# A change to a kernel

A Trainium2 kernel in Tile. Each change is traced through the code before it is run; then its result is given, and at the end why.

## The inputs

From the reference program:

~~~python
D_MODEL = 1024
BATCH = 1
SEQ = 256
DEPTH = 1
CHUNK = 64
N_META = 16
ATT_HEADS = 8
HEAD_DIM = 64
ATT_WIDTH = ATT_HEADS * HEAD_DIM
Q_BLOCK = 128
SSM_WIDTH = D_MODEL // 2
SSM_GROUP = 16
SSM_GROUPS = SSM_WIDTH // SSM_GROUP
SSM_STATE = 64
N_EXPERTS = 32
TOP_K = 4
D_EXPERT = D_MODEL
SWIGLU_LIMIT = 7.0
SWIGLU_ALPHA = 1.702
LN_EPS = 1e-5
DEEPNORM_ALPHA = (2.0 * DEPTH) ** 0.25
DEEPNORM_BETA = (8.0 * DEPTH) ** -0.25
Q_OFF = 0
K_OFF = Q_OFF + ATT_WIDTH
V_OFF = K_OFF + ATT_WIDTH
F_OFF = V_OFF + ATT_WIDTH
U_OFF = F_OFF + ATT_HEADS
GA_OFF = U_OFF + SSM_WIDTH
GB_OFF = GA_OFF + D_MODEL
IN_COLS = GB_OFF + D_MODEL
kernel_name = "hybrid_fox_s5_moe_deepnorm"
~~~

The reference program's inputs, by name, type and shape:

~~~text
x: float32 [1, 256, 1024]
meta: float32 [16, 1024]
ln_in_g: float32 [1024]
ln_in_b: float32 [1024]
w_in: float32 [1, 1024, 4104]
b_f: float32 [1, 8]
w_up_a: float32 [1, 512, 1024]
w_up_b: float32 [1, 512, 1024]
w_o: float32 [1, 1024, 1024]
ssm_a_re: float32 [1, 32, 64]
ssm_a_im: float32 [1, 32, 64]
ssm_log_dt: float32 [1, 32]
ssm_b_re: float32 [1, 32, 64, 16]
ssm_b_im: float32 [1, 32, 64, 16]
ssm_c_re: float32 [1, 32, 16, 64]
ssm_c_im: float32 [1, 32, 16, 64]
ssm_d: float32 [1, 32, 16]
w_glu: float32 [1, 512, 512]
b_glu: float32 [1, 512]
ln1_g: float32 [1, 1024]
ln1_b: float32 [1, 1024]
w_router: float32 [1, 1024, 32]
b_router: float32 [1, 32]
w_gate: float32 [1, 32, 1024, 1024]
b_gate: float32 [1, 32, 1024]
w_up: float32 [1, 32, 1024, 1024]
b_up: float32 [1, 32, 1024]
w_down: float32 [1, 32, 1024, 1024]
b_down: float32 [1, 32, 1024]
ln2_g: float32 [1, 1024]
ln2_b: float32 [1, 1024]
~~~

## The kernel

This version passes the check below. Parts that the changes do not touch are left out, as marked.

~~~python
import math
from contextlib import ExitStack
import concourse.bass as bass
import concourse.tile as tile
from concourse import mybir
from concourse.masks import make_identity
from concourse._compat import with_exitstack
F32 = mybir.dt.float32
F32R = mybir.dt.float32r
BF16 = mybir.dt.bfloat16
I32 = mybir.dt.int32
U32 = mybir.dt.uint32
AF = mybir.ActivationFunctionType
ALU = mybir.AluOpType
AX = mybir.AxisListType
PSUM = bass.MemoryType.PSUM
ENG = mybir.EngineType
P = 128
D = 1024
KD = D // P
SEQ = 256
NMETA = 16
T = SEQ + NMETA
NH = 8
DH = 64
NG = 32
NC_ = 16
NS = 64
NPAIR = NG // 2
NE = 32
NWA, NWB, NWC = 4, 7, 4
NLEV = 9
HP = 120
CH = T // 2
M0 = NMETA // 2
TOPK = 4
CAP = 64
EPS = 1e-5
ALPHA = 2.0 ** 0.25
MAGIC = 12582912.0
NEG = -3.0e38
V_OFF, F_OFF, U_OFF, GA_OFF, GB_OFF, IN_COLS = 1024, 1536, 1544, 2056, 3080, 4104
@with_exitstack
def hybrid_trunk_kernel(ctx: ExitStack, tc: tile.TileContext, x, meta, ln_in_g, ln_in_b, w_in, b_f,
                        w_up_a, w_up_b, w_o, a_re, a_im, log_dt, b_re, b_im, c_re, c_im, ssm_d,
                        w_glu, b_glu, ln1_g, ln1_b, w_router, b_router, w_gate, b_gate, w_up, b_up,
                        w_down, b_down, ln2_g, ln2_b, out, dbg=None):
    nc = tc.nc
    V, S, G, TE = nc.vector, nc.scalar, nc.gpsimd, nc.tensor
    def dump(name, ap):
        if dbg and name in dbg:
            nc.gpsimd.dma_start(dbg[name], ap)
    def bc(ap, axis, n):
        a = ap.unsqueeze(axis)
        shape = list(a.shape)
        shape[axis] = n
        return a.broadcast_to(shape)
    x2 = x.rearrange("b t d -> (b t) d")
    out2 = out.rearrange("b t d -> (b t) d")
    const = ctx.enter_context(tc.tile_pool(name="const", bufs=1))
    keep = ctx.enter_context(tc.tile_pool(name="keep", bufs=1))
    wA = ctx.enter_context(tc.tile_pool(name="wA", bufs=NWA))
    front, scan, att = ExitStack(), ExitStack(), ExitStack()
    ps = front.enter_context(tc.tile_pool(name="ps", bufs=6, space=PSUM))
    fk = ctx.enter_context(tc.tile_pool(name="fk", bufs=1, side="right"))
    sp = scan.enter_context(tc.tile_pool(name="sp", bufs=1, side="right"))
    psb = scan.enter_context(tc.tile_pool(name="psb", bufs=1, space=PSUM))
    ap_ = att.enter_context(tc.tile_pool(name="ap", bufs=1, side="right"))
    order = ExitStack()
    order.enter_context(tc.manual_schedule(engines={ENG.PE, ENG.SP}))
    def pst(cols, dt=F32, rows=P):
        t = ps.tile([P, 512], F32, name="ps", tag="ps")
        return t[:rows, :cols]
    xall = ap_.tile([P, 2, D], F32, name="xall", tag="pr1")
    xt = [xall[:, i] for i in range(2)]
    mt = ap_.tile([P, D], F32, name="mt", tag="pr0")
    ident = const.tile([P, P], F32, name="ident")
# ... lines 78 to 80 left out
    prow0 = sp.tile([P, P], F32, name="prow0", tag="y", bufs=1)
    prow = sp.tile([P, P], F32, name="prow")
    prow2 = sp.tile([P, P], F32, name="prow2", tag="ya", bufs=1)
    ldt = sp.tile([16, 2], F32, name="ldt")
    def slab(src, kt, parts=2):
        n = src.shape[1] // 2
        src = src.rearrange("(k p) n -> p k n", p=P)
        vs = []
        for i in range(2):
            v_ = wA.tile([P, 2048], F32, name="w", tag="w")[:, :kt * n].rearrange("p (k n) -> p k n", n=n)
            nc.sync.dma_start(v_, src[:, :, i * n:(i + 1) * n])
            vs.append(v_)
        return vs
    def wslice(c0):
        return slab(w_in[0, :, c0:c0 + 512], KD)
# ... lines 96 to 109 left out
    wf = sp.tile([P, KD, NH], F32, name="wf")
# ... lines 111 to 115 left out
    bt = [ap_.tile([P, NPAIR, NC_], F32, name=f"bt{i}", tag="pT", bufs=4) for i in range(2)]
    for t_, a in zip(bt, (b_re, b_im)):
        nc.sync.dma_start(t_, a.rearrange("l (j g) p c -> (l g p) j c", g=2))
    ctt = ap_.tile([P, 2, 4, NS], F32, name="ctt", tag="vmz")
# ... lines 120 to 123 left out
    wr = sp.tile([P, KD, NE], F32, name="wr")
    brow = sp.tile([1, NE], F32, name="brow")
    nc.sync.dma_start(wr, w_router[0].rearrange("(k p) n -> p k n", p=P))
    nc.sync.dma_start(brow, b_router)
    identb = ap_.tile([P, P], BF16, name="identb")
    identr = const.tile([P, P], F32R, name="identr")
    cmask = ap_.tile([P, P], BF16, name="cmask")
    ones = const.tile([P, T], F32, name="ones")
    warm = const.tile([P, 1], F32, name="warm")
    S.activation(warm, ident[:, 0:1], AF.Identity)
    S.copy(identr, ident)
    wfp = ap_.tile([P, KD, P], F32, name="wfp", tag="vn")
    bz = sp.tile([P, 4, 2, 224], F32, name="bz")
    qA = keep.tile([P, NH, SEQ], F32, name="qA", tag="gate0")
    kA = keep.tile([P, NH, T], F32, name="kA", tag="gate1")
    wrg = keep.tile([P, KD, NE], F32, name="wrg")
    rsum = keep.tile([P, 2 * NE], F32, name="rsum")
    iot = const.tile([P, CAP], F32, name="iot")
    ioe = const.tile([P, NE], F32, name="ioe")
    tri = const.tile([P, P], BF16, name="tri")
    onesb = const.tile([P, P], BF16, name="onesb")
    def rsqrt(y, v):
        r, n = v.shape
        ti = const.tile([P, 3], I32, name="nti", tag="nti", bufs=3)[:r, :n]
        t, p = (const.tile([P, 3], F32, name="nt", tag="nt", bufs=6)[:r, :n] for _ in range(2))
        V.tensor_single_scalar(ti, v.bitcast(I32), 1, ALU.logical_shift_right)
        V.tensor_scalar(y.bitcast(I32), ti, -1.0, float(0x5F3759DF), op0=ALU.mult, op1=ALU.add)
        for _ in range(2):
            V.tensor_mul(t, y, v)
            V.tensor_mul(t, t, y)
            V.tensor_scalar(p, t, 0.375, -1.25, op0=ALU.mult, op1=ALU.add)
            V.tensor_mul(p, p, t)
            V.scalar_tensor_tensor(y, p, 1.875, y, op0=ALU.add, op1=ALU.mult)
    def rsqrt_half(y, hv):
        ti = const.tile([P, 1], I32, name="nti1", tag="nti1", bufs=3)
        t = const.tile([P, 1], F32, name="nt1", tag="nt1", bufs=3)
        V.tensor_single_scalar(ti, hv.bitcast(I32), 1, ALU.logical_shift_right)
        V.tensor_scalar(y.bitcast(I32), ti, -1.0, float(0x5F3759DF - (1 << 22) - (1 << 31)),
                        op0=ALU.mult, op1=ALU.add)
        for _ in range(3):
            V.scalar_tensor_tensor(t, y, hv, y, op0=ALU.mult, op1=ALU.mult)
            V.scalar_tensor_tensor(y, t, -1.5, y, op0=ALU.add, op1=ALU.mult)
    def stats(src, mv, rows=P):
        st = const.tile([P, 2, 6], F32, name="st", tag="st", bufs=3)
        for c in range(2):
            V.bn_stats(st[:rows, c], src[:rows, c * 512:(c + 1) * 512])
        V.bn_aggr(mv[:rows], st[:rows])
    pcol0 = sp.tile([P, 16], F32, name="pcol0")
    pcol = keep.tile([P, NROW], F32, name="pcol")
    pcol2 = keep.tile([P, 16], F32, name="pcol2")
    hTh = fk.tile([P, KD, T], F32R, name="hTh", tag="hTh")
    hTl = fk.tile([P, KD, T], F32R, name="hTl", tag="hTl")
    def col(r, n=1):
        return pcol[:, r:r + n]
    def col2(r, n=1):
        return pcol2[:, r:r + n]
    def lo(eng, dst, full, hi):
        eng.tensor_sub(dst, full, hi.bitcast(F32))
    whs = fk.tile([P, 4, 512], F32R, name="whs", tag="whs")
    wls = fk.tile([P, 4, 512], F32R, name="wls", tag="wls")
    piece = [0]
    def halves(views, w=P, low=True, hi=()):
        out = []
        with tc.high_priority(offset=HP):
            for v_, eng in views:
# ... lines 189 to 192 left out
                if eng in hi:
                    V.tensor_copy(wh, v_)
                else:
                    S.copy(wh, v_)
                if low:
                    lo(eng, wl, v_, wh)
                out += [(wh[:, k], wl[:, k]) for k in range(nk)] if low else [(wh, wl)]
        return out
    def mm3(pt, lh, ll, rh, rl, first, last):
        TE.matmul(pt, lh, rh, start=first, stop=False)
        TE.matmul(pt, lh, rl, start=False, stop=False)
        TE.matmul(pt, ll, rh, start=False, stop=last)
    def project(w, j, n0, n1):
        v_ = w[j // 2][:, :, (j % 2) * P:(j % 2 + 1) * P]
        hl = halves([(v_[:, 0:4], V), (v_[:, 4:8], G)])
        pt = pst(n1 - n0)
        for k in range(KD):
            mm3(pt, *hl[k], hTh[:, k, n0:n1], hTl[:, k, n0:n1], k == 0, k == KD - 1)
        return pt
    uT = sp.tile([P, 4, T], F32, name="uT")
    def u_tile(j):
        S.copy(uT[:, j], project(wu, j, 0, T))
    rs3, nm3, va3 = (const.tile([P, 3], F32, name=n) for n in ("rs3", "nm3", "va3"))
    mv3 = const.tile([P, 3, 2], F32, name="mv3")
    with tc.manual_schedule(engines={ENG.DVE, ENG.Activation, ENG.Pool}):
# ... lines 218 to 242 left out
        for k in range(KD):
# ... lines 244 to 248 left out
            hf_ = sp.tile([P, T], F32, name="hf_", tag="p2", bufs=3)
            eng = G if k % 2 else V
            S.activation(hf_, pt, AF.Identity, scale=pcol0[:, k:k + 1], bias=pcol0[:, 8 + k:9 + k])
            if k % 2:
                G.tensor_scalar(hTh[:, k], hf_, 1.0, 1.0, op0=ALU.mult, op1=ALU.mult)
            else:
                V.tensor_copy(hTh[:, k], hf_)
            lo(eng, hTl[:, k], hf_, hTh[:, k])
        pt = pst(T)
# ... lines 258 to 277 left out
    def pt16(name):
        return sp.tile([P, NPAIR], F32, name=name)
    def texp(dst, src, tag):
        a, n, b = (pt16(f"{tag}{i}") for i in range(3))
        ni = sp.tile([P, NPAIR], I32, name=f"{tag}i")
# ... lines 283 to 303 left out
    pw2 = sp.tile([P, NLEV], F32, name="pw2")
    for i in range(NLEV):
        G.memset(pw2[:, i:i + 1], float(2 ** i))
    def reduce_2pi(dst, src, n):
        V.tensor_scalar(n, src, 1.0 / (2 * math.pi), MAGIC, op0=ALU.mult, op1=ALU.add)
        V.tensor_scalar_add(n, n, -MAGIC)
        V.scalar_tensor_tensor(dst, n, -C1, src, op0=ALU.mult, op1=ALU.add)
        V.scalar_tensor_tensor(dst, n, -C2, dst, op0=ALU.mult, op1=ALU.add)
        V.scalar_tensor_tensor(dst, n, -C3, dst, op0=ALU.mult, op1=ALU.add)
    reduce_2pi(hf, th, nn)
    NW = NLEV * NPAIR
    aw, nw, hw, h2, sn, cs = (sp.tile([P, NW], F32, name=n, tag=t_, bufs=b_) for n, t_, b_ in
# ... lines 316 to 324 left out
        V.scalar_tensor_tensor(sn, sn, c, h2, op0=ALU.add, op1=ALU.mult)
    V.scalar_tensor_tensor(sn, sn, 1.0, hw, op0=ALU.add, op1=ALU.mult)
    V.tensor_scalar_mul(cs, h2, -1.0 / f(14))
    for c in (1.0 / f(12), -1.0 / f(10), 1.0 / f(8), -1.0 / f(6), 1.0 / f(4), -1.0 / f(2)):
        V.scalar_tensor_tensor(cs, cs, c, h2, op0=ALU.add, op1=ALU.mult)
    V.tensor_scalar_add(cs, cs, 1.0)
    ew = sp.tile([P, 2, NW], F32, name="ew")
# ... lines 332 to 336 left out
    are, aim = col(R_ARE, 16), col(R_AIM, 16)
# ... lines 338 to 354 left out
    bb = sp.tile([P, 4, NPAIR, NC_], F32, name="bb")
    q1 = ap_.tile([P, NPAIR, NC_], F32, name="q1", tag="pT", bufs=4)
    q2 = ap_.tile([P, NPAIR, NC_], F32, name="q2", tag="pT", bufs=4)
# ... lines 358 to 364 left out
    msk = sp.tile([P, 2], F32, name="msk")
# ... lines 366 to 368 left out
    cT = [sp.tile([P, 512], F32, name=f"cT{i}") for i in range(2)]
    for i in range(2):
        cz = sp.tile([P, 4, 2, NS], F32, name="cz", tag="E", bufs=2)
        for g2 in range(2):
            V.tensor_scalar(cz[:, :, g2], ct[i], msk[:, g2:g2 + 1], 1.0 if i == 0 else -1.0,
                            op0=ALU.mult, op1=ALU.mult)
        pt = pst(512)
# ... lines 376 to 378 left out
    cL = [sp.tile([P, NPAIR, 32], F32, name=f"cL{i}") for i in range(2)]
    ct0, ct1 = (t_.rearrange("p (j c) -> p j c", c=32) for t_ in cT)
    for o, x0, x1, op in ((0, ct0, ct1, ALU.add), (1, ct1, ct0, ALU.subtract)):
        q3 = sp.tile([P, NPAIR, 32], F32, name="q3", tag="E", bufs=2)
# ... lines 383 to 386 left out
    E0 = sp.tile([P, 2, NPAIR, 16], F32, name="E0")
    def double(eng, E, n, m, lev, j0, nj):
        c0 = (lev + 1) * NPAIR + j0
        lc, ls = (bc(ew[:, i, c0:c0 + nj], 2, m).unsqueeze(1).broadcast_to([P, 2, nj, m]) for i in range(2))
        tmp = sp.tile([P, 512], F32, name="etmp", tag="etmp")[:, :2 * nj * m].rearrange("p (r j n) -> p r j n", r=2, j=nj)
        eng.tensor_mul(E[:, :, :, n:n + m], E[:, :, :, 0:m], lc)
        eng.tensor_mul(tmp, E[:, :, :, 0:m], ls)
        eng.tensor_sub(E[:, 0, :, n:n + m], E[:, 0, :, n:n + m], tmp[:, 1])
        eng.tensor_add(E[:, 1, :, n:n + m], E[:, 1, :, n:n + m], tmp[:, 0])
# ... lines 396 to 398 left out
    def tables(q):
        E = sp.tile([P, 2, 4, CH], F32, name="E", tag="E", bufs=2)
        j0 = 4 * q
        S.copy(E[:, :, :, 0:16], E0[:, :, j0:j0 + 4])
        n, lev = 16, 4
        while n < CH:
            m = min(n, CH - n)
            double(V, E, n, m, lev, j0, 4)
            n, lev = n + m, lev + 1
        Es[q] = E
    Ws, pys = {}, {}
    Ms = {}
    def scan_b(u):
# ... lines 412 to 416 left out
        bT = sp.tile([P, 4, 2, P], F32, name="bT", tag="bT", bufs=2)
# ... lines 418 to 432 left out
        if h == 1:
            M = sp.tile([P, P], F32, name="M", tag="M", bufs=2)
            S.copy(M, Ms[q])
            Ms[q] = M
        W = sp.tile([P, 2, 2, CH], F32, name="W", tag="p1", bufs=3)
        Ws[u] = W, bT
    def scan_u(u):
        q, h = u // 2, u % 2
        E, (W, bT) = Es[q], Ws[u]
        pb = psb.tile([P, 2, 512], F32, name="pb", tag="pb")
# ... lines 443 to 449 left out
        p2 = sp.tile([P, 2, 2, CH], F32, name="p2", tag="p2", bufs=3)
# ... lines 451 to 458 left out
        p2 = sp.tile([P, 2, 2, CH], F32, name="p2", tag="p2", bufs=3)
# ... lines 460 to 463 left out
    y2T = fk.tile([P, 4, SEQ], F32, name="y2T", tag="y2T", bufs=1)
    y2hl = keep.tile([P, 2, 4, SEQ], F32R, name="y2hl", tag="acc")
    y2h, y2l = y2hl[:, 0], y2hl[:, 1]
    def scan_out(u):
        q, h = u // 2, u % 2
        if h == 0:
            pys[q] = pst(SEQ)
        py = pys[q]
        W = Ws[u][0]
# ... lines 473 to 479 left out
        if h == 1:
            TE.matmul(py[:, :P], Ms[q], uT[:, q, NMETA::2], start=False, stop=True, skip_group_check=True)
            y = sp.tile([P, T], F32, name="y", tag="y", bufs=1)[:, :SEQ]
            ya = sp.tile([P, T], F32, name="ya", tag="ya", bufs=1)[:, :SEQ]
# ... lines 484 to 501 left out
    pt = pst(2 * NE)
# ... lines 503 to 510 left out
    pt = project([wfp], 0, 0, T)
    fx = sp.tile([P, T], F32, name="fx", tag="y", bufs=1)
    fa = sp.tile([P, T], F32, name="fa", tag="ya", bufs=1)
    Ft = ap_.tile([P, T], F32, name="Ft")
# ... lines 515 to 517 left out
    S.activation(fa, fa, AF.Ln, bias=1.0)
    V.scalar_tensor_tensor(fx, fx, 0.0, fa, op0=ALU.min, op1=ALU.subtract)
    V.tensor_tensor_scan(Ft, ones, fx, 0.0, ALU.mult, ALU.add)
    for par, (ba, b2) in enumerate(((64, 96), (0, 32))):
        with tc.issue_after(amark.ins):
            S.copy(kA[b2:b2 + NH, par::2], bc(ident[b2:b2 + NH, b2 + par:b2 + NH:2], 2, T))
            S.copy(qA[ba:ba + NH, par::2], bc(ident[ba:ba + NH, ba + par:ba + NH:2], 2, SEQ))
        S.mul(kA[ba:ba + NH, par::2], bc(Ft[ba:ba + NH], 1, 4), -1.0)
        S.copy(qA[b2:b2 + NH, par::2], bc(Ft[b2:b2 + NH, NMETA:], 1, 4))
    def k_tile(j):
        pt = project(wk, j, 0, T)
        S.copy(kA[0:64, 2 * j], pt[0:64])
        S.copy(kA[64:128, 2 * j + 1], pt[64:128])
    def q_tile(j):
        pt = project(wq, j, NMETA, T)
        S.mul(qA[0:64, 2 * j], pt[0:64], 0.125)
        S.mul(qA[64:128, 2 * j + 1], pt[64:128], 0.125)
    vT = ap_.tile([P, 4, T], F32, name="vT")
    def v_tile(j):
        S.copy(vT[:, j], project(wv, j, 0, T))
# ... lines 538 to 555 left out
    pr = [ap_.tile([P, NH, NMETA + (i + 1) * P], F32, name=f"pr{i}", tag=f"pr{i}") for i in range(2)]
    def scores(h):
        for i in range(2):
            n = NMETA + (i + 1) * P
            sc = pst(n)
            TE.matmul(sc, qA[:, h, i * P:(i + 1) * P], kA[:, h, :n], start=True, stop=False)
            TE.matmul(sc[:, n - P:], identb, cmask, start=False, stop=True)
            sm = ap_.tile([P, 3], F32, name="sm", tag="sm", bufs=4)
            V.reduce_max(sm[:, 0:1], sc, AX.X, negate=True)
            S.activation(pr[i][:, h], sc, AF.Exp, bias=sm[:, 0:1], accum_out=sm[:, 1:2])
            V.reciprocal(sm[:, 2:3], sm[:, 1:2])
            S.mul(pr[i][:, h], pr[i][:, h], sm[:, 2:3])
# ... lines 568 to 590 left out
    vmz = ap_.tile([P, 4, P], F32, name="vmz", tag="vmz")
# ... lines 592 to 595 left out
            S.copy(vmz[g * 64:g * 64 + 64, j, 16 * h:16 * h + 16], vT[g * 64:g * 64 + 64, j, 0:NMETA])
    vm = ap_.tile([P, 512], F32, name="vm")
    vn = ap_.tile([P, 2, 512], F32, name="vn", tag="vn")
    for dst, src in ((vm, lambda j: vmz[:, j]), (vn[:, 0], lambda j: vT[:, j, 16:144]),
                     (vn[:, 1], lambda j: vT[:, j, 144:272])):
        pt = pst(512)
        for j in range(4):
            TE.transpose(pt[:, j * P:(j + 1) * P], src(j), ident)
        S.copy(dst, pt)
    scan_u(5)
    scan_b(6)
    pm = ap_.tile([P, SEQ], F32, name="pm")
    pt = pst(SEQ)
    for i in range(2):
        pmc = ap_.tile([P, NH, NMETA], F32, name="pmc", tag="pmc", bufs=2)
        S.copy(pmc, pr[i][:, :, 0:NMETA])
        TE.transpose(pt[:, i * P:(i + 1) * P], pmc.rearrange("p h s -> p (h s)"), ident)
    S.copy(pm, pt)
    yahl = keep.tile([P, 2, 4, SEQ], F32R, name="yahl", tag="z1")
    yah, yal = yahl[:, 0], yahl[:, 1]
    def values(j):
        pa = pst(SEQ)
        pTs = []
        for g in range(2):
            h = 2 * j + g
            pt = pst(384)
            TE.transpose(pt[:, 0:P], pr[0][:, h, 16:144], ident)
            TE.transpose(pt[:, P:2 * P], pr[1][:, h, 16:144], ident)
            TE.transpose(pt[:, 2 * P:3 * P], pr[1][:, h, 144:272], ident)
            pT = ap_.tile([P, 384], F32, name="pT", tag="pT", bufs=4)
            S.copy(pT, pt)
            pTs.append(pT)
        TE.matmul(pa, vm[:, j * P:(j + 1) * P], pm, start=True, stop=False, skip_group_check=True)
        for g in range(2):
            h = 2 * j + g
            TE.matmul(pa[g * 64:g * 64 + 64], vn[:, 0, h * 64:h * 64 + 64], pTs[g][:, 0:256],
                      start=False, stop=False, skip_group_check=True)
        for g in range(2):
            h = 2 * j + g
            TE.matmul(pa[g * 64:g * 64 + 64, P:], vn[:, 1, h * 64:h * 64 + 64], pTs[g][:, 256:384],
                      start=False, stop=True, skip_group_check=True)
        S.mul(yah[:, j], pa, 0.5 / ALPHA)
        V.scalar_tensor_tensor(yal[:, j], pa, 0.5 / ALPHA, yah[:, j].bitcast(F32), op0=ALU.mult, op1=ALU.subtract)
    values(0)
    scan_out(4)
    values(1)
    values(2)
    scan_u(6)
    scan_b(7)
    values(3)
    att.close()
    moe = ExitStack()
    wC = moe.enter_context(tc.tile_pool(name="wC", bufs=NWC, reuse_waits="tile"))
    pools = {"wA": wA, "wC": wC, "fk": fk, "keep": keep}
    ready = {}
    nload = [0]
    slots = [("wC", "w")] * NWC + [("wB", "w")] * (NWB - 4) + [("wA", "w")] * NWA + [("keep", "gate1")]
    slots += [("wB", "w")] * 4 + [("fk", t_) for t_ in ("whs", "wls", "hTh", "hTl")]
    def expert_load(w, e, qtr):
        key = (w.tensor.name, e, qtr)
        if key in ready:
            return ready.pop(key)
        pool, tag = slots[nload[0] % len(slots)]
        nload[0] += 1
        t_ = pools[pool].tile([P, 2048], F32, name="w", tag=tag).rearrange("p (k n) -> p k n", n=D)
        nc.sync.dma_start(t_, w[0, e, qtr * 256:qtr * 256 + 256].rearrange("(k p) n -> p k n", p=P))
        return t_
    def prefetch(n):
        seq = [(w, e, qtr) for e in range(2) for w in (w_gate, w_up) for qtr in range(4)]
        seq += [(w_down, e, qtr) for qtr in range(4) for e in range(2)]
        for _ in range(n):
            w, e, qtr = seq[nload[0]]
            ready[(w.tensor.name, e, qtr)] = expert_load(w, e, qtr)
    prefetch(2)
    gate = [keep.tile([P, KD, SEQ], F32, name=f"gate{i}", tag=f"gate{i}") for i in range(2)]
    def gate_tile(i, hf_, j):
        S.activation(gate[i][:, 4 * hf_ + j], project(wg[2 * i + hf_], j, NMETA, T), AF.Tanh, scale=0.5)
    gate_tile(0, 0, 0)
    scan_out(5)
    gate_tile(0, 0, 1)
    gate_tile(0, 0, 2)
    scan_u(7)
    gate_tile(0, 0, 3)
    wua = slab(w_up_a[0], 4)
    gate_tile(0, 1, 0)
    gate_tile(0, 1, 1)
    scan_out(6)
    gate_tile(0, 1, 2)
    gate_tile(0, 1, 3)
    wg.append(wslice(GB_OFF))
    prefetch(2)
    def up(w, yh, yl, d):
        n = w[0].shape[2] // P
        v_ = w[d // n][:, :, (d % n) * P:(d % n + 1) * P]
        hl = halves([(v_, G if d % 2 else V)])
        pt = pst(SEQ)
        for k in range(4):
            mm3(pt, *hl[k], yh[:, k], yl[:, k], k == 0, k == 3)
        return pt
    def up_a(d):
        pt = up(wua, yah, yal, d)
        V.scalar_tensor_tensor(gate[0][:, d], gate[0][:, d], 1.0, pt, op0=ALU.add, op1=ALU.mult)
    up_a(0)
    up_a(1)
    scan_out(7)
    up_a(2)
    up_a(3)
    wg.append(wslice(GB_OFF + 512))
    scan.close()
    bp = moe.enter_context(tc.tile_pool(name="bp", bufs=1, side="right"))
    mk = front.enter_context(tc.tile_pool(name="mk", bufs=2, side="right"))
    pw = front.enter_context(tc.tile_pool(name="pw", bufs=1, space=PSUM))
    wB = moe.enter_context(tc.tile_pool(name="wB", bufs=NWB, reuse_waits="tile"))
    pools["wB"] = wB
    wo = []
    for i in range(4):
        t_ = wB.tile([P, 2048], F32, name="w", tag="w").rearrange("p (k n) -> p k n", n=D)
        nc.sync.dma_start(t_, w_o[0, 256 * i:256 * i + 256].rearrange("(k p) n -> p k n", p=P))
        wo.append(t_)
    gate_tile(1, 0, 0)
    gate_tile(1, 0, 1)
    up_a(4)
    up_a(5)
    gate_tile(1, 0, 2)
    gate_tile(1, 0, 3)
    up_a(6)
    up_a(7)
    wg_ = slab(w_glu[0], 4)
    for j in range(4):
        gate_tile(1, 1, j)
    prefetch(NWB - 4)
    wub = slab(w_up_b[0], 4)
    po = [pw.tile([P, 2, 512], F32, name="po", tag="po"), [pst(512), pst(512)]]
    po[0] = [po[0][:, n] for n in range(2)]
    for i in range(2):
        for k in range(KD):
            ts = slice(NMETA + i * P, NMETA + (i + 1) * P)
            pt = po[i][k // 4][:, (k % 4) * P:(k % 4 + 1) * P]
            for j, h_ in enumerate((hTh, hTl)):
                TE.matmul(pt, h_[:, k, ts], identr, start=j == 0 and k % 4 == 0, stop=False, skip_group_check=True)
    bh = mk.tile([P, 4], F32, name="bh")
    V.tensor_scalar_mul(bh, col2(R_BGLU, 4), 0.5)
    ybh, ybl = yah, yal
    for j in range(4):
        pt = up(wg_, y2h, y2l, j)
        tg = mk.tile([P, SEQ], F32, name="tg", tag="tg")
        S.activation(tg, pt, AF.Tanh, scale=0.25, bias=bh[:, j:j + 1])
        V.scalar_tensor_tensor(tg, tg, 1.0, y2T[:, j], op0=ALU.add, op1=ALU.mult)
        S.copy(ybh[:, j], tg)
        lo(V, ybl[:, j], tg, ybh[:, j])
    bias = bp.tile([3 * NE, D], F32, name="bias")
    for j, src in enumerate((b_gate, b_up, b_down)):
        nc.sync.dma_start(bias[NE * j:NE * j + NE], src[0])
    mTh = fk.tile([P, KD, SEQ], F32R, name="mTh", tag="hTh")
    mTl = fk.tile([P, KD, SEQ], F32R, name="mTl", tag="hTl")
    prefetch(NWA)
    for d in range(KD):
        pt = up(wub, ybh, ybl, d)
        m2 = mk.tile([P, SEQ], F32, name="m2", tag="m2")
        V.scalar_tensor_tensor(m2, gate[1][:, d], 1.0, pt, op0=ALU.add, op1=ALU.mult)
        V.scalar_tensor_tensor(m2, m2, 0.125 / ALPHA, gate[0][:, d], op0=ALU.mult, op1=ALU.add)
        S.copy(mTh[:, d], m2)
        lo(V, mTl[:, d], m2, mTh[:, d])
    z1 = keep.tile([P, 2, D], F32, name="z1", tag="z1")
    comb = keep.tile([P, 2, NE], F32, name="comb")
    maskb = keep.tile([P, 2, NE], BF16, name="maskb")
    posm = keep.tile([P, 2, NE], F32, name="posm")
    over = keep.tile([P, 2, NE], F32, name="over")
    sts = [const.tile([P, 2, 6], F32, name="sts", tag="st", bufs=3) for _ in range(2)]
    norms = [None, None]
    def raw(i):
        with tc.high_priority(offset=HP):
            for n in range(2):
                S.copy(z1[:, i, n * 512:n * 512 + 512], po[i][n])
                V.bn_stats(sts[i][:, n], po[i][n])
            mv = const.tile([P, 2], F32, name="mv", tag="mv", bufs=2)
            V.bn_aggr(mv, sts[i])
            va, rs, nm = (const.tile([P, 1], F32, name=n, tag=n, bufs=2) for n in ("va", "rs", "nm"))
            nb = mk.tile([P, NE], F32, name="nb", tag="nb")
            V.tensor_scalar(va, mv[:, 1:2], EPS / ALPHA ** 2, 0.5, op0=ALU.add, op1=ALU.mult)
            rsqrt_half(rs, va)
            V.scalar_tensor_tensor(nm, mv[:, 0:1], -1.0, rs, op0=ALU.mult, op1=ALU.mult)
            V.scalar_tensor_tensor(nb, rsum[:, :NE], nm, rsum[:, NE:], op0=ALU.mult, op1=ALU.add)
        norms[i] = rs, nm, nb
    def normed(i):
        rs, nm, _ = norms[i]
        S.activation(z1[:, i, :512], z1[:, i, :512], AF.Identity, scale=rs, bias=nm)
        V.tensor_scalar(z1[:, i, 512:], z1[:, i, 512:], rs, nm, op0=ALU.mult, op1=ALU.add)
    z1T = [None, None]
    xy = keep.tile([P, 2, KD, P], F32, name="xy", tag="gate0")
    XT = xy[:, 0]
    Ysb = xy[:, 1].rearrange("p k n -> p (k n)")
    def affine(k, out_, in_):
        if k % 2:
            V.tensor_scalar(out_, in_, col(R_L1G + k), col(R_L1B + k), op0=ALU.mult, op1=ALU.add)
        else:
            S.activation(out_, in_, AF.Identity, scale=col(R_L1G + k), bias=col(R_L1B + k))
    def transposed(i):
        z1T[i] = xy[:, 1] if i else fk.tile([P, KD, P], F32, name="z1T", tag="y2T")
        for k4 in range(2):
            pt = pst(512)
            for k in range(4):
                TE.transpose(pt[:, k * P:(k + 1) * P], z1[:, i, (4 * k4 + k) * P:(4 * k4 + k + 1) * P], ident)
            (S.copy if k4 else V.tensor_copy)(z1T[i][:, 4 * k4:4 * k4 + 4].rearrange("p k n -> p (k n)"), pt)
    def route(i):
        pl = pst(NE)
        for k in range(KD):
            TE.matmul(pl, z1T[i][:, k], wrg[:, k], start=k == 0, stop=k == KD - 1)
        rs, _, nb = norms[i]
        lg = mk.tile([P, NE], F32, name="lg", tag="lg")
        m8 = mk.tile([P, 8], F32, name="m8", tag="m8")
        x8 = mk.tile([P, 8], U32, name="x8", tag="x8")
        f8 = mk.tile([P, 8], F32, name="f8", tag="f8")
        oh = mk.tile([P, TOPK, NE], F32, name="oh", tag="oh")
        with tc.high_priority(offset=HP):
            V.scalar_tensor_tensor(lg, pl, rs, nb, op0=ALU.mult, op1=ALU.add)
            V.max(m8, lg)
            V.max_index(x8, m8, lg)
            V.tensor_copy(f8, x8)
            V.tensor_tensor(oh, bc(ioe, 1, TOPK), bc(f8[:, :TOPK], 2, NE), ALU.is_equal)
            with nc.allow_low_precision(reason="sums of zeros and ones"):
                V.tensor_reduce(maskb[:, i], oh.rearrange("p j e -> p e j"), AX.X, ALU.add)
        return m8, oh
    def positions(i):
        pq = pst(NE)
        TE.matmul(pq, tri, maskb[:, i], start=True, stop=i == 0)
        if i == 1:
            TE.matmul(pq, onesb, maskb[:, 0], start=False, stop=True)
        V.scalar_tensor_tensor(posm[:, i], pq, 1.0, maskb[:, i], op0=ALU.add, op1=ALU.mult)
    def weigh(i, m8, oh):
        wt = mk.tile([P, 8], F32, name="wt", tag="wt")
        V.tensor_scalar_mul(wt[:, 4:5], m8[:, 0:1], -1.0)
        S.activation(wt[:, 0:4], m8[:, 0:4], AF.Exp, bias=wt[:, 4:5], accum_out=wt[:, 5:6])
        V.reciprocal(wt[:, 6:7], wt[:, 5:6])
        V.tensor_scalar_mul(wt[:, 0:4], wt[:, 0:4], wt[:, 6:7])
        V.tensor_mul(oh, oh, bc(wt[:, 0:4], 2, NE))
        V.tensor_reduce(comb[:, i], oh.rearrange("p j e -> p e j"), AX.X, ALU.add)
        V.scalar_tensor_tensor(over[:, i], posm[:, i], float(CAP), comb[:, i], op0=ALU.is_gt, op1=ALU.mult)
    def mm3_acc(pt, lh, ll, rh, rl, last):
        TE.matmul(pt, lh, rh, start=False, stop=False, skip_group_check=True)
        TE.matmul(pt, lh, rl, start=False, stop=False, skip_group_check=True)
        TE.matmul(pt, ll, rh, start=False, stop=last, skip_group_check=True)
    for k in range(KD):
        v_ = wo[k // 2][:, k % 2].rearrange("p (a n) -> p a n", a=2)
        hl = halves([(v_[:, 0:1], V), (v_[:, 1:2], G)], w=512)
        for n in range(2):
            mm3_acc(po[0][n], mTh[:, k, 0:P], mTl[:, k, 0:P], *hl[n], k == KD - 1)
    raw(0)
    def gather_mm(pts, sel, i):
        for k in range(KD):
            TE.matmul(pts[k // 4][:, (k % 4) * P:(k % 4 + 1) * P], z1[:, i, k * P:(k + 1) * P],
                      sel[:, i].rearrange("p e s -> p (e s)"), start=i == 0 and k % 4 == 0, stop=i == 1,
                      skip_group_check=True)
    def select(sel, p, i0, i1):
        V.tensor_tensor(sel[:, i0:i1], iot.unsqueeze(1).unsqueeze(1).broadcast_to([P, i1 - i0, 2, CAP]),
                        bc(posm[:, i0:i1, 2 * p:2 * p + 2], 3, CAP), ALU.is_equal)
    sel0 = mk.tile([P, 2, 2, CAP], F32, name="sel0", tag="sel0", bufs=1)
    pts0 = pw.tile([P, 2, 512], F32, name="po", tag="po")
    pts0 = [pts0[:, n] for n in range(2)]
    for k in range(KD):
        v_ = wo[k // 2][:, k % 2].rearrange("p (a n) -> p a n", a=2)
        hl = halves([(v_[:, 0:1], V), (v_[:, 1:2], G)], w=512)
        for n in range(2):
            mm3_acc(po[1][n], mTh[:, k, P:], mTl[:, k, P:], *hl[n], k == KD - 1)
        if k == 1:
            transposed(0)
            normed(0)
        elif k == 3:
            r0 = route(0)
        elif k == 5:
            positions(0)
            select(sel0, 0, 0, 1)
        elif k == 6:
            gather_mm(pts0, sel0, 0)
    prefetch(1 + 4 + 4)
    raw(1)
    transposed(1)
    normed(1)
    r1 = route(1)
    positions(1)
    select(sel0, 0, 1, 2)
    gather_mm(pts0, sel0, 1)
    for k in range(KD):
        affine(k, XT[:, k], pts0[k // 4][:, (k % 4) * P:(k % 4 + 1) * P])
    weigh(0, *r0)
    weigh(1, *r1)
    pq = pst(NE)
    for i in range(2):
        TE.matmul(pq, onesb, maskb[:, i], start=i == 0, stop=i == 1)
    cnt = keep.tile([P, NE + 1], F32, name="cnt")
    cnti = keep.tile([P, NE + 1], I32, name="cnti")
    V.tensor_copy(cnt[:, 0:NE], pq)
    V.reduce_max(cnt[:, NE:NE + 1], cnt[:, 0:NE], AX.X)
    V.tensor_copy(cnti, cnt)
    dump("z1", z1)
    dump("posm", posm)
    front.close()
    mp = moe.enter_context(tc.tile_pool(name="mp", bufs=1, side="right", reuse_waits="tile"))
    pg = moe.enter_context(tc.tile_pool(name="pg", bufs=2, space=PSUM, reuse_waits="tile"))
    py_ = moe.enter_context(tc.tile_pool(name="py", bufs=1, space=PSUM, reuse_waits="tile"))
    px = moe.enter_context(tc.tile_pool(name="px", bufs=2, space=PSUM, reuse_waits="tile"))
    ups = fk.tile([P, 2, 512], F32, name="ups", tag="y2T")
    acc = keep.tile([P, 2, D], F32, name="acc", tag="acc")
    def broadcast(r, n):
        pt = px.tile([P, 512], F32, name="px", tag="px")
        for k in range(4):
            TE.matmul(pt[:, k * P:(k + 1) * P], col(r + 4 * n + k).broadcast_to([P, P]), ident,
                      start=k == 0, stop=k == 3, skip_group_check=True)
        return pt
    def residual():
        for n in range(2):
            ns = slice(n * 512, n * 512 + 512)
            pg_, pb_ = broadcast(R_L1G, n), broadcast(R_L1B, n)
            for i in range(2):
                a = acc[:, i, ns]
                V.scalar_tensor_tensor(a, z1[:, i, ns], ALPHA, pg_, op0=ALU.mult, op1=ALU.mult)
                V.scalar_tensor_tensor(a, pb_, ALPHA, a, op0=ALU.mult, op1=ALU.add)
    def weights(p, sel):
        V.tensor_mul(sel, sel, bc(comb[:, :, 2 * p:2 * p + 2], 3, CAP))
        pt = px.tile([P, 512], F32, name="px", tag="px")
        for i in range(2):
            TE.transpose(pt[:, i * P:(i + 1) * P], sel[:, i].rearrange("p e s -> p (e s)"), ident)
        selT = mp.tile([P, SEQ], F32, name="selT", tag="selT", bufs=2)
        S.copy(selT, pt[:, :SEQ])
        return selT
    def gather(p):
        sel = mp.tile([P, 2, 2, CAP], F32, name="sel", tag="sel", bufs=1)
        select(sel, p, 0, 2)
        if p:
            pts = [px.tile([P, 512], F32, name="px", tag="px") for _ in range(2)]
            for i in range(2):
                gather_mm(pts, sel, i)
            for k in range(KD):
                affine(k, XT[:, k], pts[k // 4][:, (k % 4) * P:(k % 4 + 1) * P])
            return weights(p, sel)
        return sel
    def gate_up(e):
        c0 = CAP * (e % 2)
        pos_ = []
        for j, (w, tag) in enumerate(((w_gate, "pg"), (w_up, "pu"))):
            pt = pg.tile([P, 512], F32, name=tag, tag=tag)
            for qtr in range(4):
                wt = expert_load(w, e, qtr)
                for k in range(2):
                    kk = 2 * qtr + k
                    for n in range(2):
                        TE.matmul(pt[64 * n:64 * n + 64], XT[:, kk, c0:c0 + CAP], wt[:, k, n * 512:n * 512 + 512],
                                  start=kk == 0, stop=False, skip_group_check=True)
            bs = slice(NE * j, NE * j + NE)
            for n in range(2):
                TE.matmul(pt[64 * n:64 * n + 64], ident[bs, NE * j + e:NE * j + e + 1].broadcast_to([NE, CAP]),
                          bias[bs, n * 512:n * 512 + 512], start=False, stop=True, skip_group_check=True)
            pos_.append(pt)
        return pos_
    def activate(e, pgt, put):
        up = ups[:, e % 2]
        V.tensor_scalar_min(pgt, pgt, 7.0)
        S.activation(up, pgt, AF.Sigmoid, scale=1.702)
        V.tensor_mul(up, up, pgt)
        V.tensor_scalar(put, put, 7.0, -7.0, op0=ALU.min, op1=ALU.max)
        V.scalar_tensor_tensor(up, put, 1.0, up, op0=ALU.add, op1=ALU.mult)
        return up
    def act_T(up):
        pt = px.tile([P, 512], F32, name="px", tag="px")
        for j in range(4):
            TE.transpose(pt[:, j * P:(j + 1) * P], up[:, j * P:(j + 1) * P], ident)
        aT = mp.tile([P, 4, 2, CAP], F32, name="aT", tag="aT", bufs=2)
        S.copy(aT.rearrange("p j h s -> p (j h s)"), pt)
        return aT
    def down(p, aTs):
        Yp = py_.tile([P, 2, 512], F32, name="Yp", tag="Yp")
        for qtr in range(4):
            wd = [expert_load(w_down, 2 * p + g, qtr) for g in range(2)]
            for k, n in ([(0, 0), (0, 1), (1, 0), (1, 1)] if qtr < 3 else [(0, 0), (1, 0), (0, 1), (1, 1)]):
                half, j = qtr // 2, 2 * (qtr % 2) + k
                for g in range(2):
                    TE.matmul(Yp[64 * g:64 * g + 64, n], aTs[g][:, j, half],
                              wd[g][:, k, n * 512:n * 512 + 512],
                              start=qtr == 0 and k == 0, stop=qtr == 3 and k == 1, skip_group_check=True)
        for n in range(2):
            dst = Ysb[:, n * 512:n * 512 + 512]
            if n:
                S.copy(dst, Yp[:, n])
            else:
                V.tensor_copy(dst, Yp[:, n])
    def combine(p, selT):
        for i in range(2):
            for n in range(2):
                pt = px.tile([P, 512], F32, name="px", tag="px")
                ns = slice(n * 512, n * 512 + 512)
                TE.matmul(pt, selT[:, i * P:(i + 1) * P], Ysb[:, ns], start=True, stop=True)
                V.tensor_add(acc[:, i, ns], acc[:, i, ns], pt)
    def down_bias(i):
        pt = px.tile([P, 512], F32, name="px", tag="px")
        bs = slice(2 * NE, 3 * NE)
        TE.matmul(pt[bs, 0:P], comb[:, i], ident, start=True, stop=True)
        cbT = mp.tile([P, SEQ], F32, name="cbT", tag="selT", bufs=2)[:, :P]
        V.tensor_copy(cbT[bs], pt[bs, 0:P])
        for n in range(2):
            pt = px.tile([P, 512], F32, name="px", tag="px")
            ns = slice(n * 512, n * 512 + 512)
            TE.matmul(pt, cbT[bs], bias[bs, ns], start=True, stop=True)
            V.tensor_add(acc[:, i, ns], acc[:, i, ns], pt)
    selT = gather(0)
    prev = None
    for p in range(NE // 2):
        upA = activate(0, *gate_up(2 * p))
        if prev is not None:
            combine(p - 1, prev)
        else:
            residual()
            down_bias(0)
            down_bias(1)
            selT = weights(0, selT)
        upB = activate(1, *gate_up(2 * p + 1))
        aA = act_T(upA)
        nxt = gather(p + 1) if p + 1 < NE // 2 else None
        aB = act_T(upB)
        if p + 1 < NE // 2:
            down(p, (aA, aB))
        prev = selT
        selT = nxt
    for qtr in range(4):
        for g in range(2):
            e = NE - 2 + g
            ready[w_down.tensor.name, e, qtr] = expert_load(w_down, e, qtr)
    gb2 = keep.tile([P, 2, D], F32, name="gb2", tag="gate1")
    for j, r in enumerate((R_L2G, R_L2B)):
        for n in range(2):
            S.copy(gb2[:, j, n * 512:n * 512 + 512], broadcast(r, n))
    order.close()
    anyc = nc.values_load(cnti[0:1, NE:NE + 1], min_val=0, max_val=SEQ)
    with tc.If(anyc > CAP):
        def slot(pool):
            return pool.tile([P, 2048], F32, name="w", tag="w")
        h1Td = slot(wB).rearrange("p (k t) -> p k t", k=KD)
        for k in range(KD):
            pt = px.tile([P, 512], F32, name="px", tag="px")
            for i in range(2):
                TE.transpose(pt[:, i * P:(i + 1) * P], z1[:, i, k * P:(k + 1) * P], ident)
            affine(k, h1Td[:, k], pt[:, :SEQ])
        with tc.For_i(0, NE, 1) as e:
            ce = nc.values_load(cnti[0:1, bass.ds(e, 1)], min_val=0, max_val=SEQ)
            with tc.If(ce > CAP):
                def weights_of(w, pool):
                    ts = []
                    for qtr in range(4):
                        ts.append(slot(pool).rearrange("p (k n) -> p k n", n=D))
                        nc.sync.dma_start(ts[-1], w[0, bass.ds(e, 1), qtr * 256:qtr * 256 + 256]
                                          .rearrange("o (k p) n -> p (o k) n", p=P))
                    return ts
                scr = slot(wB)
                a, sg, br, bu = scr[:, 0:512], scr[:, 512:1024], scr[0:1, 1024:], scr[32:33, 1024:]
                nc.sync.dma_start(br, b_gate[0, bass.ds(e, 1), :])
                nc.sync.dma_start(bu, b_up[0, bass.ds(e, 1), :])
                aT = slot(wB).rearrange("p (k t) -> p k t", k=KD)
                wg_e, wu_e = weights_of(w_gate, wB), weights_of(w_up, wA)
                for i in range(2):
                    for n in range(2):
                        ns = slice(n * 512, n * 512 + 512)
                        pts = []
                        for ws, bb_, r, tag in ((wg_e, br, 0, "pg"), (wu_e, bu, 32, "pu")):
                            pt = pg.tile([P, 512], F32, name=tag, tag=tag)
                            TE.matmul(pt, ones[r:r + 1, 0:P], bb_[:, ns], start=True, stop=False)
                            for k in range(KD):
                                TE.matmul(pt, h1Td[:, k, i * P:(i + 1) * P], ws[k // 2][:, k % 2, ns],
                                          start=False, stop=k == KD - 1)
                            pts.append(pt)
                        V.tensor_scalar_min(a, pts[0], 7.0)
                        S.activation(sg, a, AF.Sigmoid, scale=1.702)
                        V.tensor_mul(sg, sg, a)
                        V.tensor_scalar(a, pts[1], 7.0, -7.0, op0=ALU.min, op1=ALU.max)
                        V.scalar_tensor_tensor(a, a, 1.0, sg, op0=ALU.add, op1=ALU.mult)
                        pt = px.tile([P, 512], F32, name="px", tag="px")
                        for j in range(4):
                            TE.transpose(pt[:, j * P:(j + 1) * P], a[:, j * P:(j + 1) * P], ident)
                        V.tensor_copy(aT[:, 4 * n:4 * n + 4, i * P:(i + 1) * P],
                                      pt.rearrange("p (k t) -> p k t", k=4))
                wd_e = weights_of(w_down, wA)
                for i in range(2):
                    for n in range(2):
                        ns = slice(n * 512, n * 512 + 512)
                        pt = px.tile([P, 512], F32, name="px", tag="px")
                        for k in range(KD):
                            TE.matmul(pt, aT[:, k, i * P:(i + 1) * P], wd_e[k // 2][:, k % 2, ns],
                                      start=k == 0, stop=k == KD - 1)
                        V.scalar_tensor_tensor(acc[:, i, ns], pt, over[:, i, bass.ds(e, 1)], acc[:, i, ns],
                                               op0=ALU.mult, op1=ALU.add)
    with tc.manual_schedule(engines={ENG.PE, ENG.SP, ENG.DVE, ENG.Activation, ENG.Pool}):
        fin = [[pg.tile([P, 512], F32, name=t_, tag=t_) for t_ in ("pg", "pu")] for _ in range(2)]
        for i in range(2):
            for n in range(2):
                TE.matmul(fin[i][n], ident, acc[:, i, n * 512:n * 512 + 512], start=True, stop=False)
        down(NE // 2 - 1, (aA, aB))
        st2, mv2, va2, rs2, nm2 = ([const.tile([P, c], F32, name=f"{n}{i}") for i in range(2)] for n, c in
                                   (("st2", 12), ("mv2", 2), ("va2", 1), ("rs2", 1), ("nm2", 1)))
        for n in range(2):
            for i in range(2):
                TE.matmul(fin[i][n], prev[:, i * P:(i + 1) * P], Ysb[:, n * 512:n * 512 + 512], start=False, stop=True)
                V.bn_stats(st2[i][:, 6 * n:6 * n + 6], fin[i][n])
        for i in (1, 0):
            V.bn_aggr(mv2[i], st2[i].rearrange("p (c s) -> p c s", c=2))
        for i in (1, 0):
            V.tensor_scalar(va2[i], mv2[i][:, 1:2], EPS, 0.5, op0=ALU.add, op1=ALU.mult)
        rsqrt_half(rs2[1], va2[1])
        V.scalar_tensor_tensor(nm2[1], mv2[1][:, 0:1], -1.0, rs2[1], op0=ALU.mult, op1=ALU.mult)
        rsqrt_half(rs2[0], va2[0])
        for i, n in ((1, 1), (0, 0), (0, 1), (1, 0)):
            ns = slice(n * 512, (n + 1) * 512)
            a = acc[:, i, ns]
            if (i, n) == (1, 1):
                S.activation(a, fin[i][n], AF.Identity, scale=rs2[i], bias=nm2[i])
                G.tensor_mul(a, a, gb2[:, 0, ns])
                G.tensor_add(a, a, gb2[:, 1, ns])
            else:
                V.scalar_tensor_tensor(a, fin[i][n], mv2[i][:, 0:1], gb2[:, 0, ns], op0=ALU.subtract, op1=ALU.mult)
                V.scalar_tensor_tensor(a, a, rs2[i], gb2[:, 1, ns], op0=ALU.mult, op1=ALU.add)
            (nc.scalar if n else nc.sync).dma_start(out2[i * P:(i + 1) * P, ns], a)
    moe.close()
_INS = ["x", "meta", "ln_in_g", "ln_in_b", "w_in", "b_f", "w_up_a", "w_up_b", "w_o", "ssm_a_re", "ssm_a_im",
        "ssm_log_dt", "ssm_b_re", "ssm_b_im", "ssm_c_re", "ssm_c_im", "ssm_d", "w_glu", "b_glu", "ln1_g", "ln1_b",
        "w_router", "b_router", "w_gate", "b_gate", "w_up", "b_up", "w_down", "b_down", "ln2_g", "ln2_b"]
_OUTS = [((1, 256, 1024), "float32")]
def kernel(**inputs):
    import numpy as _np
    import concourse.bacc as _bacc
    import concourse.tile as _tile
    from concourse import mybir as _mybir
    from concourse.bass_utils import run_bass_kernel_spmd as _run
    nc = _bacc.Bacc("TRN2", target_bir_lowering=False, num_devices=1)
    arrays, args = {}, []
    for name in _INS:
        a = _np.ascontiguousarray(inputs[name])
        arrays[f"in_{name}_dram"] = a
        args.append(nc.dram_tensor(f"in_{name}_dram", a.shape, _mybir.dt.from_np(a.dtype), kind="ExternalInput").ap())
    for i, (shape, dtype) in enumerate(_OUTS):
        dt = _mybir.dt.from_np(_np.dtype(dtype))
        args.append(nc.dram_tensor(f"out_{i}_dram", shape, dt, kind="ExternalOutput").ap())
    with _tile.TileContext(nc, schedule_with_timeline_sim=True) as tc:
        hybrid_trunk_kernel(tc, *args)
    r = _run(nc, [arrays], core_ids=[0])
    return r.results[0]["out_0_dram"]
~~~

## The check

Each version is built for the chip and then run in the instruction-level simulator with its race detector on. The run must end, and the outputs must be finite and agree with the reference within bounds. A version can fail by a data race, a semaphore race, a deadlock, NaN or inf, wrong values, a read of memory that it has not written, or a refusal by the build. The simulator fills memory that was never written with NaN and refuses most reads of bytes that still belong to an earlier tile. Tile gives a tile its slot at its first write; tiles of one tag take their slots in the order in which the code first writes them, while other ready work may be reordered; a deadlock over slots is found when the kernel is built.

## Change 1, to the kernel above

~~~diff
--- before.py
+++ after.py
@@ -1000,15 +1000,16 @@
     prev = None
     for p in range(NE // 2):
         upA = activate(0, *gate_up(2 * p))
-        if prev is not None:
-            combine(p - 1, prev)
-        else:
+        if p == 1:
             residual()
             down_bias(0)
             down_bias(1)
-            selT = weights(0, selT)
+        if p:
+            combine(p - 1, prev)
         upB = activate(1, *gate_up(2 * p + 1))
         aA = act_T(upA)
+        if p == 0:
+            selT = weights(0, selT)
         nxt = gather(p + 1) if p + 1 < NE // 2 else None
         aB = act_T(upB)
         if p + 1 < NE // 2:
~~~

### Trace

1. The diff has three hunks inside `for p in range(NE // 2)`.
 - `if prev is not None` / `else` becomes `if p == 1:` around `residual()`, `down_bias(0)` and `down_bias(1)`. It touches `acc`, `z1`, `comb`, `bias`, PSUM tag "px" (bufs=2) and SBUF tag "selT" (bufs=2, through `cbT`).
 - `if p: combine(p - 1, prev)` now stands after that block. It touches `prev`, `Ysb`, "px" and `acc`.
 - `selT = weights(0, selT)` moves behind `aA = act_T(upA)` at p == 0. It touches `sel`, "px" and "selT".

2. Python names by trip.
 - p=0: `selT` holds the raw `sel` from `gather(0)`. `weights(0, selT)` turns it into a [P, 256] tile S0. `gather(1)` then returns S1. At the end, `prev = selT` gives S0 and `selT = nxt` gives S1.
 - p=1: `combine(0, prev)` reads S0; `gather(2)` makes S2.
 - p=15: `nxt` is None, `combine(14, prev)` runs, and `prev` ends as S15 for the tail.
 Every name is bound before its use, so this closes.

3. Does the single "sel" slot survive the later `weights(0)`? `sel` has bufs=1. `gather(1)` first writes its own `sel` in `select(sel, p, 0, 2)`. The last readers of the old one are the two `TE.transpose(pt[:, i * P:(i + 1) * P], sel[:, i]...` in `weights(0)`, which still precede `gather(1)` in code. The new write waits only on earlier PE work. Closed by the position of `nxt = gather(p + 1)`.

4. Is `acc` seeded before it is accumulated? `combine` does `V.tensor_add(acc[:, i, ns], acc[:, i, ns], pt)`, and `residual()` writes every (i, n) of `acc`. At p=0 nothing adds, since `if p:` is false. At p=1 `residual()` precedes `down_bias` and `combine` in the code, so tracked write and read dependencies hold that order. No unwritten read and no lost sum arises here.

5. PSUM "px" at p=0: `act_T(upA)` takes one tile, `weights(0)` one, `gather(1)` two for `pts` and one inside `weights`, and `act_T(upB)` one. Each older tile has its evacuation (`S.copy`, or `affine` for the pair) depending only on earlier PE work. At p=1, `residual()` holds two, `pg_` and `pb_`, both read before the next pair is needed. That closes for the bank slots.

6. SBUF tag "selT" also serves `cbT = mp.tile([P, SEQ], F32, name="cbT", tag="selT", bufs=2)`. First-write order before the change: cbT0, cbT1, S0, S1, S2, and so on. cbT0 and cbT1 are consumed by the `down_bias` matmuls before S0 and S1 take their slots. S2 at p=1 replaces S0, after `combine(0, S0)`.

7. Order after the change: S0 (p=0), S1 (p=0), cbT0 (p=1), cbT1 (p=1), S2 (p=1).
 - S0 takes slot 0 and S1 takes slot 1.
 - cbT0 is first written by `V.tensor_copy(cbT[bs], pt[bs, 0:P])` and needs a free slot.
 - S0 is free only after its last reader, `TE.matmul(pt, selT[:, i * P:(i + 1) * P], Ysb[:, ns], ...)` in `combine(0, prev)`.
 - S1 is free only after `combine(1, prev)` at p=2.
 Neither slot can be free before `combine(0, ...)` has run on PE.

8. Can PE run `combine(0)` first? `order.enter_context(tc.manual_schedule(engines={ENG.PE, ENG.SP}))` is in force until `order.close()`, after this loop, so PE instructions keep code order. On PE at p=1 that order is: the broadcasts, `TE.matmul(pt[bs, 0:P], comb[:, 0], ident)`, `TE.matmul(pt, cbT[bs], bias[bs, ns])`, the same for i=1, then the `combine(0)` matmuls. The second of these reads cbT0, so it needs the copy; the copy needs slot 0; slot 0 needs the `combine(0)` matmuls, which stand behind it in the PE stream. The cycle is closed. DVE being free to reorder does not help, because the copy itself lacks a slot. A third slot does not exist: both allocations say `bufs=2`.

9. Remaining place: `Ysb` is written by `down(0, ...)` at the end of p=0 and read by `combine(0)` at p=1; `down(1)` comes after that. The order is as before. `z1` and `comb` stay live in `keep` and are not rewritten between p=0 and p=1. Both close.

10. Weighing: seeding, "sel", "px" and the names all hold. The one fault is the two-slot "selT" tag, with S0 and S1 both live when cbT0 asks for space. PE code order makes it certain on every schedule. It should appear while slots are assigned at build, before any value is computed, as a deadlock.

Verdict before the run: it deadlocks (chance of passing: 3 in 100).

### Result

The version deadlocked.

~~~text
DeadlockException: Deadlock detected!
Tile sel_3796 (needed by I-3797, InstTensorTensor from kernel.py::850) is waiting for a slot of tag 'sel' (without tag= or offset=, a tile's tag is its name) of pool 'mp' (bufs=1); all of that tag's slots are held by sel_3567.
Tile w_3687 (needed by I-3688, InstDMACopy from kernel.py::661) is waiting for a slot of tag 'w' (without tag= or offset=, a tile's tag is its name) of pool 'wB' (bufs=7); all of that tag's slots are held by w_3502, w_3508, w_3514, w_3520, w_3633, w_3635, w_3645.
Tile cbT_3471 (needed by I-3472, InstTensorCopy from kernel.py::993) is waiting for a slot of tag 'selT' of pool 'mp' (bufs=2); all of that tag's slots are held by selT_3296, selT_3330.
If the tiles on a line above must be live at the same time, raise bufs= for their tag or give some of them another tag.
  line 1135, in kernel: with _tile.TileContext(nc, schedule_with_timeline_sim=True) as tc:
~~~

## Trying a fix

Step 8 already found this cycle: `cbT_3471`, needed by I-3472, waits for tag `selT`, whose two slots S0 and S1 hold as `selT_3296` and `selT_3330`. The `sel_3796` and `w_3687` lines are followers. Calling `combine` before `down_bias` frees S0 without another buffer.

~~~diff
--- before.py
+++ after.py
@@ -1003,8 +1003,9 @@
         if p == 1:
             residual()
+        if p:
+            combine(p - 1, prev)
+        if p == 1:
             down_bias(0)
             down_bias(1)
-        if p:
-            combine(p - 1, prev)
         upB = activate(1, *gate_up(2 * p + 1))
         aA = act_T(upA)
~~~

The `combine(0)` matmuls now precede both `cbT` copies and need only S0 and `Ysb`, so S0's slot frees for cbT0. cbT1 follows cbT0's matmuls, and S2 follows cbT1, while S1 stays live until p=2. `residual()` still seeds `acc` first. No space is added; only the order of float additions changes. The remaining risk is a second slot cycle hidden by the first, though the printed order of "px" and "sel" shows none. Chance of passing: 92 in 100.

The patched version passed the check.

The run confirms that `down_bias` behind `combine(0)` removes the slot cycle at the build; the patched version was not run on a chip. It cures the fault and keeps what the change moved: `residual()` and `down_bias` stay at p == 1, and `weights(0)` stays behind `act_T(upA)` at p == 0. It gives up the chance for the `down_bias` matmuls to run on PE before `Ysb` is ready. No run tested a third "selT" buffer.

## Why change 1 failed

Two rules decide the case. When all slots of a tag are held, a new tile needs one whose last reader can still run, and `manual_schedule(engines={ENG.PE, ENG.SP})` keeps PE in code order. A reader that stands on PE behind work that waits for the slot can never free it.

Before the change, `down_bias` ran at p=0, ahead of the first selT tile. Each `cbT` was consumed before S0 and S1 asked for slots, so the shared tag was safe.

On a chip. The build stops while the instructions are being ordered, so no program exists and nothing reaches a chip.

The trace in hindsight. Steps 7 and 8 decided it, and they hold: the run that deadlocked named their tag, and the patched version passed once the release of S0 stood ahead of the `cbT` matmuls.

Step 1 miscounts the diff: it is printed as one hunk with three edits, not three hunks, and nothing rests on that count.

Step 3's claim about "sel" concerns p=0. The wait of sel_3796 on sel_3567 likely belongs to later trips behind the blocked PE work, not to the moved `weights(0)`. The patched version leaves "sel" as it was and passes, which supports that reading. It also keeps `residual()` ahead of every addition to `acc`, in line with step 4.

To carry over. When a block that allocates a temporary is moved to another place in the code, list the live tiles that share its tag at the new place. Compare the count with `bufs`, and check whether the release stands later in a manually ordered engine's stream than the temporary's own reader.
